# A change to a kernel

A Trainium2 kernel in Tile for eight cores. Each change is traced through the code before it is run; then its result is given, and at the end why.

## The inputs

From the reference program:

~~~python
D_MODEL = 1024
BATCH = 1
SEQ = 512
DEPTH = 1
HEAD_DIM = 64
NSA_HEADS = 6
NSA_KV_HEADS = 2
NSA_GROUP = NSA_HEADS // NSA_KV_HEADS
CMP_BLOCK = 32
CMP_STRIDE = 16
CMP_HIDDEN = 256
SLC_BLOCK = 64
SLC_TOPN = 8
WIN = 512
NSA_QB = 64
FORCE_SCORE = 1e9
DIL_PAIRS = ((128, 1), (512, 4), (2048, 16))
DIL_HPG = 2
DIL_HEADS = DIL_HPG * len(DIL_PAIRS)
DIL_QB = 128
HG_HEADS = 4
HG_DIM = 64
HG_CHUNK = 64
LB_TINY = 1e-30
D_FF = 4 * D_MODEL
PLE_DIM = 256
EPS = 1e-6
NEG = -1e30
NSA_Q_W = NSA_HEADS * HEAD_DIM
NSA_KV_W = NSA_KV_HEADS * HEAD_DIM
DIL_W = DIL_HEADS * HEAD_DIM
HG_W = HG_HEADS * HG_DIM
IN_WIDTHS = (NSA_Q_W,) + (NSA_KV_W,) * 6 + (3 * NSA_HEADS,) + (DIL_W,) * 3 + (HG_W,) * 4
IN_TOTAL = sum(IN_WIDTHS)
MIX_W = NSA_Q_W + DIL_W + HG_W
kernel_name = 'hybrid_nsa_dilated_hgrn2_parallel'
_drawn_inputs = setup_float32
def setup_float32(seed: int = 0) -> dict:
    key = jax.random.key(0)
    ks = jax.random.split(key, 18)
    f32 = jnp.float32
    def nrm(k, shape, fan_in):
        return jax.random.normal(k, shape, f32) * (fan_in ** -0.5)
    def gain(k, shape):
        return 1.0 + 0.05 * jax.random.normal(k, shape, f32)
    return {
        'x': jax.random.normal(ks[0], (BATCH, SEQ, D_MODEL), f32),
        'p': jax.random.normal(ks[1], (DEPTH, BATCH, SEQ, PLE_DIM), f32),
        'w_in': nrm(ks[2], (DEPTH, D_MODEL, IN_TOTAL), D_MODEL),
        'w_out': nrm(ks[3], (DEPTH, MIX_W, D_MODEL), MIX_W),
        'cmp_pos': 0.02 * jax.random.normal(ks[4], (DEPTH, 2, CMP_BLOCK, HEAD_DIM), f32),
        'cmp_w1': nrm(ks[5], (DEPTH, 2, CMP_BLOCK * HEAD_DIM, CMP_HIDDEN), CMP_BLOCK * HEAD_DIM),
        'cmp_w2': nrm(ks[6], (DEPTH, 2, CMP_HIDDEN, HEAD_DIM), CMP_HIDDEN),
        'hg_lb': 0.1 * jax.random.normal(ks[7], (DEPTH, HG_W), f32),
        'g_pre_mix': gain(ks[8], (DEPTH, D_MODEL)),
        'g_post_mix': gain(ks[9], (DEPTH, D_MODEL)),
        'g_pre_mlp': gain(ks[10], (DEPTH, D_MODEL)),
        'g_post_mlp': gain(ks[11], (DEPTH, D_MODEL)),
        'w_up': nrm(ks[12], (DEPTH, D_MODEL, D_FF), D_MODEL),
        'w_down': nrm(ks[13], (DEPTH, D_FF, D_MODEL), D_FF),
        'g_ple': gain(ks[14], (DEPTH, D_MODEL)),
        'w_ple_gate': nrm(ks[15], (DEPTH, D_MODEL, D_MODEL), D_MODEL),
        'w_ple_proj': nrm(ks[16], (DEPTH, PLE_DIM, D_MODEL), PLE_DIM),
    }
def setup_float32(seed=0):
    import zlib
    import numpy as np
    out = dict(_drawn_inputs(seed))
    spreads = {}
    factors = {'cmp_pos': 6.727, 'g_ple': 23.925}
    for name, (base, spread) in spreads.items():
        noise = np.random.default_rng([zlib.crc32(name.encode()), seed]).standard_normal(out[name].shape)
        drawn = base * np.exp(spread * noise) if base else spread * noise
        out[name] = jnp.asarray(drawn.astype(out[name].dtype))
    for name, factor in factors.items():
        out[name] = (out[name] * factor).astype(out[name].dtype)
    return out
def setup_inputs():
    return {k: jnp.asarray(v).astype(jnp.bfloat16) for k, v in setup_float32(0).items()}
~~~

## The kernel

This version passes the check below. Parts that the changes do not touch are left out, as marked.

~~~python
import ml_dtypes
import numpy as np
import concourse.bass as bass
from concourse import mybir
BF = mybir.dt.bfloat16
F32 = mybir.dt.float32
ALU = mybir.AluOpType
ACT = mybir.ActivationFunctionType
AX = mybir.AxisListType
G8 = [list(range(8))]
EPS = 1e-6
BIG = 1e30
NQ, NKC, NKS, NVS, NGATE = 0, 384, 640, 768, 1152
DQ, DK, DV, HQ, HF, HI, HGG = 1170, 1554, 1938, 2322, 2578, 2834, 3090
def input_shard_spec():
    eight = ("core_a", "core_b", "hbm")
    return {
        "p": (None, None, eight, None),
        "w_up": (None, None, eight),
        "w_down": (None, eight, None),
    }
def _tables():
# ... lines 23 to 65 left out
    const = np.concatenate([np.eye(128), np.full((128, 128), 1.0 / 1024), np.kron(np.eye(2), np.full((64, 64), 1.0 / 64))], 1).astype(bf)
    return nsa, small, dil, msk.reshape(128, 448).astype(bf), sh, const
def kernel(tc, ins, outs):
    nc = tc.nc
    V, S, P, T = nc.vector, nc.scalar, nc.gpsimd, nc.tensor
# ... lines 71 to 82 left out
    hgn = pid // 2
    with (
        tc.sbuf_pool(name="sb", bufs=1) as sb,
        tc.sbuf_pool(name="wk", bufs=2) as wk,
        tc.psum_pool(name="ps", bufs=1) as psp,
    ):
        S.preload_act_table_set("natural_log_exp_and_others")
        early_cm = tc.sbuf_pool(name="early", bufs=1)
        early = early_cm.__enter__()
        def ps(name, dt=F32, tag="n"):
            return psp.tile([128, 2048 // (4 if dt == F32 else 2)], dt, name=name, tag=tag, bufs={"n": 2, "t": 1, "o": 1, "c": 1, "d": 1, "h": 2}[tag])
        persist = {"const", "wup", "wdn", "eps", "send", "recvt", "gT", "xr", "pph", "gs", "xO", "whg", "wpp", "pT",
                   "wo8", "pin", "xo", "wgt", "gl"}
        cur = [early]
        def tl(shape, name, dt=BF):
            return (sb if name in persist else cur[0]).tile(shape, dt, name=name)
        def ld(out, in_, eng=None):
            (eng or nc.sync).dma_start(out=out, in_=in_)
        W = ins["w_in"][0].rearrange("(k p) c -> p k c", p=128)
        x = tl([128, 4, 1024], "x")
        xin = ins["x"][0].rearrange("(t p) d -> p t d", p=128)
        gbc = tl([128, 1024], "gbc")
        const = tl([128, 384], "const")
        gl = tl([56, 128], "gl")
        ld(x[:, 0, :], xin[:, 0, :])
        ld(gbc[:], ins["g_pre_mix"][0:1, :].to_broadcast([128, 1024]), S)
        ld(x[:, 1, :], xin[:, 1, :])
        ld(const[:], t_const[:, :], S)
        ld(x[:, 2, :], xin[:, 2, :])
        ld(x[:, 3, :], xin[:, 3, :], S)
        ident = const[:, 0:128]
        ones1k = const[:, 128:256]
        ones64 = const[:, 256:384]
        small = tl([128, 100], "small", F32)
# ... lines 117 to 128 left out
        dilm = tl([128, 768], "dilm", F32)
        xo = tl([64, 1024], "xo")
        pin = tl([64, 256], "pin")
        whg = tl([128, 8, 256], "whg")
        wo8 = tl([128, 8, 1024], "wo8")
        wup = tl([128, 8, 512], "wup")
        wdn = tl([128, 4, 1024], "wdn")
        wpp = tl([128, 2, 1024], "wpp")
        wgt = tl([128, 8, 1024], "wgt")
        wo = ins["w_out"][0]
        ld(wV[:, :, 0:64], W[:, :, bass.ds(NVS + kv * 64 + br * 256, 64)])
        ld(wV[:, :, 64:128], W[:, :, bass.ds(HI + hgn * 64, 64)])
# ... lines 141 to 148 left out
        for gi, nm_ in enumerate(["g_pre_mix", "g_post_mix", "g_pre_mlp", "g_post_mlp", "g_ple"]):
# ... lines 150 to 174 left out
        eps = tl([128, 1], "eps", F32)
# ... lines 176 to 196 left out
        zz = tl([128, 512], "zz")
        V.memset(zz[:], 0.0)
        def warm(n, src, tag):
            pw = ps("pw", tag=tag)
            for _ in range(n):
                T.matmul(pw[:], zz[:, 0:128], src, start=True, stop=True)
# ... lines 203 to 210 left out
        def x_s(t):
            junk = wk.tile([128, 1024], BF, name="junk", tag="junk")
            S.activation(junk[:], x[:, t, :], ACT.Square, accum_out=ssq[:, t:t + 1])
            S.activation(rs0[:, t:t + 1], ssq[:, t:t + 1], ACT.Ln, bias=eps[:], scale=1.0 / 1024)
            S.activation(rs0[:, t:t + 1], rs0[:, t:t + 1], ACT.Exp, scale=-0.5)
        def x_g(t):
            xgs[t] = wk.tile([128, 1024], BF, name="xg", tag="xg")
            V.tensor_tensor(xgs[t][:], x[:, t, :], gbc[:], ALU.mult)
        def x_n(t):
            xns[t] = wk.tile([128, 1024], BF, name="xn", tag="xn")
            V.tensor_scalar(xns[t][:], xgs[t][:], rs0[:, t:t + 1], None, ALU.mult)
        def x_t(t):
            pt = ps("pt", BF, "n")
            for k in range(8):
                T.transpose(pt[:, 128 * k:128 * k + 128], xns[t][:, 128 * k:128 * k + 128], ident)
            (S.copy if t == 2 else V.tensor_copy)(xT[:, :, 128 * t:128 * t + 128], pt[:].rearrange("p (k t) -> p k t", k=8))
        vt = tl([128, 4, 192], "vt")
        PV = {}
        def x_v(t):
            if t % 2 == 0:
                PV[0] = ps("pv", tag="d")
            pv = PV[0]
            for k in range(8):
                T.matmul(pv[:, 192 * (t % 2):192 * (t % 2) + 192], xT[:, k, 128 * t:128 * t + 128], wV[:, k, 0:192], start=(k == 0), stop=(k == 7))
            if t % 2 == 1:
                S.copy(vt[:, t - 1:t + 1, :].rearrange("p t f -> p (t f)"), pv[:, 0:384])
        with tc.manual_schedule(engines={mybir.EngineType.Activation, mybir.EngineType.DVE}):
            x_s(0), x_g(0), x_s(1), x_g(1), x_n(0), x_s(2), x_n(1), x_g(2), x_t(0), x_s(3), x_g(3), x_n(2), x_t(1), x_n(3), x_t(2), x_t(3)
        x_v(0), x_v(1), x_v(2), x_v(3)
# ... lines 240 to 248 left out
        P.tensor_copy(xC[:].rearrange("p k (c a) -> p (k c) a", a=16),
                      xH[:].rearrange("p k (c w a) -> p (k c) w a", w=2, a=16)[:, :, bass.ds(br, 1), :].rearrange("p k w a -> p k (w a)"))
        xO = tl([128, 8, 64], "xO")
        P.tensor_copy(xO[:], xT[:, :, bass.ds(pid * 64, 64)])
        gT = tl([128, 56], "gT")
        def gain(i, a=0, b=8):
            return gT[:, 8 * i + a:8 * i + b].unsqueeze(2).to_broadcast([128, b - a, 64])
        def proj(out, w, xx):
            for k in range(8):
                T.matmul(out, w(k), xx(k), start=(k == 0), stop=(k == 7))
        def late_loads():
            P.tensor_copy(wo8[0:1, 1, 0:1], A['kca'][0:1, 0, 0:1])
            P.tensor_copy(wo8[0:1, 3, 0:1], A['kca'][0:1, 0, 0:1])
            P.tensor_copy(wo8[64:65, 3, 0:1], A['kca'][0:1, 0, 0:1])
            P.tensor_copy(wo8[0:1, 5, 0:1], A['kca'][0:1, 0, 0:1])
            P.tensor_copy(wo8[64:65, 5, 0:1], A['kca'][0:1, 0, 0:1])
            P.tensor_copy(wo8[0:1, 7, 0:1], A['kca'][0:1, 0, 0:1])
            ld(wo8[:, 1, :], wo[192 * 1:192 * 1 + 128, :])
            ld(wo8[0:64, 2 + 1, :], wo[192 * 1 + 128:192 * 1 + 192, :])
            ld(wo8[64:128, 2 + 1, :], wo[640 + 64 * 1:704 + 64 * 1, :])
            ld(wo8[0:64, 4 + 1, :], wo[384 + 64 * 1:448 + 64 * 1, :])
            ld(wo8[64:128, 4 + 1, :], wo[512 + 64 * 1:576 + 64 * 1, :])
            ld(wo8[:, 6 + 1, :], wo[768 + 128 * 1:896 + 128 * 1, :])
        A = {}
        def cmp_a():
            pgl = ps("pgl", BF, "c")
            T.transpose(pgl[:, 0:56], gl[:], ident[0:56, 0:56])
            V.tensor_copy(gT[:], pgl[:, 0:56])
            pc = ps("pc", tag="c")
            proj(pc[:], lambda k: wcmp[:, k, :], lambda k: xT[:, k, :])
            yield
            S.copy(kcs[0:64, 0, :], pc[0:64, :])
            S.copy(kcs[64:128, 0, 0:511], pc[0:64, 1:512])
            S.copy(kcs[0:64, 1, :], pc[64:128, :])
            S.copy(kcs[64:128, 1, 0:511], pc[64:128, 1:512])
            yield
            ph = ps("ph", tag="c")
            for lp in range(16):
                T.matmul(ph[0:64, 62:63], w1s[:, lp, :], gT[:, 40 + lp:41 + lp], start=(lp == 0), stop=(lp == 15))
            for lp in range(16):
                T.matmul(ph[0:64, 0:62].rearrange("p (h n) -> p h n", h=2), w1s[:, lp, :],
                         kcs[:, :, 2 * lp:2 * lp + 16 * 30 + 1:16], start=(lp == 0), stop=(lp == 15))
            yield
            pb = tl([64, 1], "pb", F32)
            V.tensor_copy(pb[:], ph[0:64, 62:63])
            z = tl([64, 62], "z", F32)
            V.tensor_scalar(z[:], ph[0:64, 0:62], pb[:], None, ALU.add)
            ze = tl([64, 62], "ze", F32)
            S.activation(ze[:], z[:], ACT.Exp, scale=-1.0)
            yield
            V.tensor_scalar(ze[:], ze[:], 1e30, 1.0, ALU.min, ALU.add)
            V.reciprocal(ze[:], ze[:])
            hid = tl([64, 62], "hid")
            V.tensor_tensor(hid[:], z[:], ze[:], ALU.mult)
            yield
            pk = ps("pk", tag="c")
            T.matmul(pk[0:64, 0:62], w2s[:], hid[:], start=True, stop=True)
            V.tensor_copy(kcp[:, :, 0:31].rearrange("p (k r) n -> p k r n", k=2), pk[0:64, 0:62].rearrange("p (k n) -> p k n", k=2).unsqueeze(2).to_broadcast([64, 2, 4, 31]))
            kca = tl([64, 8, 32], "kca")
            with tc.collective(replica_groups=G8, shared_outs=[kca[:]], sems=1) as cc:
                (recv,) = cc.sems
                cc.remote_dma_broadcast_einops(kca[:], kcp[:], remote_sem=recv, rearrange="R p S f -> S p R f")
                cc.wait_inc(recv, 16, acquire=[kca[:]])
            A["kca"] = kca
            late_loads()
        def cmp_b():
            kca, qC = A["kca"], A["qC"]
            yield
            pcs = ps("pcs", tag="c")
            for h in range(3):
                for r in range(4):
                    T.matmul(pcs[:, 31 * h:31 * h + 31], qC[:, h, :], kca[:, r, 0:31], start=(r == 0), stop=(r == 3))
            for r in range(4):
                T.matmul(pcs[0:31, 96:160], kca[:, 4 + r, 0:31], ident[0:64, 0:64], start=(r == 0), stop=(r == 3))
            cs_ = tl([128, 3, 31], "cs_", F32)
            V.tensor_tensor(cs_[:].rearrange("p h n -> p (h n)"), pcs[:, 0:93], small[:, 0:93], ALU.add)
            vc = tl([31, 64], "vc")
            V.tensor_copy(vc[:], pcs[0:31, 96:160])
            cmx = tl([128, 3], "cmx", F32)
            V.tensor_reduce(cmx[:], cs_[:], AX.X, ALU.max)
            V.tensor_tensor(cs_[:], cs_[:], cmx[:].unsqueeze(2).to_broadcast([128, 3, 31]), ALU.subtract)
            cp = tl([128, 3, 31], "cp", F32)
            S.activation(cp[:], cs_[:], ACT.Exp)
            yield
            cden = tl([128, 3], "cden", F32)
            V.tensor_reduce(cden[:], cp[:], AX.X, ALU.add)
            V.reciprocal(cden[:], cden[:])
            V.tensor_tensor(cden[:], cden[:], A["gv"][:], ALU.mult)
            cpb = tl([128, 3, 32], "cpb")
            V.tensor_tensor(cpb[:, :, 0:31], cp[:], cden[:].unsqueeze(2).to_broadcast([128, 3, 31]), ALU.mult)
            yield
            pct = ps("pct", BF, "c")
            for h in range(3):
                T.transpose(pct[0:31, 128 * h:128 * h + 128], cpb[:, h, 0:31], ident)
            cpT = tl([31, 384], "cpT")
            V.tensor_copy(cpT[:], pct[0:31, 0:384])
            yield
            pco = ps("pco", tag="c")
            T.matmul(pco[0:64, 0:128], vc[:], cpT[:, 0:128], start=True, stop=True)
            T.matmul(pco[64:128, 0:128], vc[:], cpT[:, 128:256], start=True, stop=True)
            T.matmul(pco[0:64, 128:256], vc[:], cpT[:, 256:384], start=True, stop=True)
            S.copy(send[:, :, 64:80], pco[:, 0:128].rearrange("p (s a) -> p s a", a=16))
            V.tensor_copy(send[0:64, :, 80:96], pco[0:64, 128:256].rearrange("p (s a) -> p s a", a=16))
        kT = tl([64, 512], "kT")
        k0T = tl([64, 512], "k0T")
        qT = tl([64, 3, 256], "qT")
        def nsa_q():
            pq = ps("pq")
            proj(pq[:, 0:256], lambda k: wq[:, k, 0:128], lambda k: xH[:, k, :])
            proj(pq[0:64, 256:512], lambda k: wq[:, k, 128:192], lambda k: xH[:, k, :])
            yield
# ... lines 360 to 388 left out
        U = {}
        def nsa_s(u):
# ... lines 391 to 394 left out
            ss = wk.tile([128, 512], F32, name="ss", tag="ss", bufs=3)
            mx = wk.tile([128, 1], F32, name="mx", tag="mx", bufs=6)
            V.tensor_tensor_reduce(ss[:, 0:nk], pS[:, 0:nk], nm[:, h, off:off + nk], 1.0, -3e38, ALU.add, ALU.max, mx[:])
            nmx = wk.tile([128, 1], F32, name="nmx", tag="nmx", bufs=6)
            V.tensor_scalar(nmx[:], mx[:], -1.0, None, ALU.mult)
            pr = wk.tile([128, 512], BF, name="pr", tag="pr", bufs=4)
            den = wk.tile([128, 1], F32, name="den", tag="den", bufs=6)
            S.activation(pr[:, 0:nk], ss[:, 0:nk], ACT.Exp, bias=nmx[:], accum_out=den[:])
            U[u] = (pr, den)
        def nsa_n(u):
            i, h = units[u]
            nk = 256 * (i + 1)
            pr, den = U[u]
            V.reciprocal(den[:], den[:])
            dg = wk.tile([128, 128], BF, name="dg", tag="dg", bufs=3)
            V.tensor_scalar(dg[:], ident, den[:], A["gsel"][:, i, h:h + 1], ALU.mult, ALU.mult)
            U[u] = (pr, dg)
        def nsa_t(u):
            i, h = units[u]
            nk = 256 * (i + 1)
            pr, dg = U[u]
            ptp = ps("ptp", tag="t")
            for kt in range(nk // 128):
                T.matmul(ptp[:, 128 * kt:128 * kt + 128], pr[:, 128 * kt:128 * kt + 128], dg[:], start=True, stop=True)
            prT = wk.tile([128, 512], BF, name="prT", tag="prT", bufs=4)
            S.copy(prT[:, 0:nk], ptp[:, 0:nk])
            U[u] = prT
        def nsa_pv(u):
            i, h = units[u]
            nk = 256 * (i + 1)
            if "oab" not in A:
                A["oab"] = ps("oab", tag="o")
            oab = A["oab"]
            od = oab[64 * h:64 * h + 64, 128 * i:128 * i + 128] if h < 2 else oab[0:64, 256 + 128 * i:384 + 128 * i]
            for kt in range(nk // 128):
                T.matmul(od, vt[:, kt, 0:64], U[u][:, 128 * kt:128 * kt + 128], start=(kt == 0), stop=(kt == nk // 128 - 1))
# ... lines 431 to 510 left out
        def hg_b():
# ... lines 512 to 524 left out
            for b in range(4):
# ... lines 526 to 531 left out
                else:
                    pac = wk.tile([128, 448], BF, name="pac", tag="pac")
# ... lines 534 to 549 left out
        def dil():
# ... lines 551 to 564 left out
            pS0 = ps("pS0", tag="d")
            T.matmul(pS0[:], dq[:, 0, :], k0T[:], start=True, stop=True)
            V.tensor_tensor_reduce(sd[:, 0:512], pS0[:], dilm[:, 0:512], 1.0, -3e38, ALU.add, ALU.max, dm[:, 0:1])
            yield
            pS1 = ps("pS1", tag="d")
            for g in range(2):
                T.matmul(pS1[:, 128 * g:128 * g + 128], dq[:, 1 + g, :], dk[:, g, :], start=True, stop=True)
            segs = [(0, 512), (512, 640), (640, 768)]
            for g, (a, e) in enumerate(segs[1:]):
                V.tensor_tensor_reduce(sd[:, a:e], pS1[:, 128 * g:128 * g + 128], dilm[:, a:e], 1.0, -3e38, ALU.add, ALU.max, dm[:, g + 1:g + 2])
            yield "pdv"
            pdv = ps("pdv", tag="d")
            proj(pdv[:, 0:128], lambda k: xD[:, k, :], lambda k: wV[:, k, 192:320])
            dv = tl([128, 2, 64], "dv")
            S.copy(dv[:].rearrange("p a b -> p (a b)"), pdv[:, 0:128])
            ndm = tl([128, 1], "ndm", F32)
            V.tensor_reduce(ndm[:], dm[:, 0:3], AX.X, ALU.max, negate=True)
            dden = tl([128, 1], "dden", F32)
            dp = tl([128, 768], "dp")
            S.activation(dp[:], sd[:], ACT.Exp, bias=ndm[:], accum_out=dden[:])
            yield
            V.reciprocal(dden[:], dden[:])
            V.tensor_scalar(dp[:], dp[:], dden[:], None, ALU.mult)
            yield
            pdt = ps("pdt", BF, "d")
            for i in range(6):
                T.transpose(pdt[:, 128 * i:128 * i + 128], dp[:, 128 * i:128 * i + 128], ident)
            dpT = tl([128, 768], "dpT")
            S.copy(dpT[:, 0:384], pdt[:, 0:384])
            V.tensor_copy(dpT[:, 384:768], pdt[:, 384:768])
            yield
            pdo = ps("pdo", tag="d")
            for kt in range(4):
                T.matmul(pdo[0:64, 0:128], vt[:, kt, 128:192], dpT[:, 128 * kt:128 * kt + 128], start=(kt == 0), stop=(kt == 3))
            T.matmul(pdo[64:128, 0:128], dv[:, 0, :], dpT[:, 512:640], start=True, stop=True)
            T.matmul(pdo[64:128, 128:256], dv[:, 1, :], dpT[:, 640:768], start=True, stop=True)
            S.copy(send[:, :, 96:112], pdo[:, 0:128].rearrange("p (s a) -> p s a", a=16))
            V.tensor_copy(send[64:128, :, 80:96], pdo[64:128, 128:256].rearrange("p (s a) -> p s a", a=16))
        xr = tl([128, 8, 64], "xr")
        pT = tl([128, 2, 64], "pT")
        pph = tl([128, 512], "pph", F32)
        gs = tl([128, 128], "gs", F32)
        def own():
            yield
            pxo = ps("pxo", BF, "t")
            for k in range(8):
                T.transpose(pxo[:, 64 * k:64 * k + 64], xo[:, 128 * k:128 * k + 128], ident[0:64, 0:64])
            S.copy(xr[:].rearrange("p k t -> p (k t)"), pxo[:, 0:512])
            ppt = ps("ppt", BF, "t")
            for k in range(2):
                T.transpose(ppt[:, 64 * k:64 * k + 64], pin[:, 128 * k:128 * k + 128], ident[0:64, 0:64])
            S.copy(pT[:].rearrange("p k t -> p (k t)"), ppt[:, 0:128])
            ppp = ps("ppp")
            for m in range(8):
                for k in range(2):
                    T.matmul(ppp[:, 64 * m:64 * m + 64], wpp[:, k, 128 * m:128 * m + 128], pT[:, k, :], start=(k == 0), stop=(k == 1))
            S.mul(pph[:], ppp[:], 0.5)
            pgg = ps("pgg")
            for n in range(2):
                proj(pgg[:, 64 * n:64 * n + 64], lambda k: whg[:, k, 128 * n:128 * n + 128], lambda k: xO[:, k, :])
            S.activation(gs[:], pgg[:, 0:128], ACT.Exp, scale=-1.0)
            V.tensor_scalar(gs[:], gs[:], 1e18, 1.0, ALU.min, ALU.add)
            S.activation(gs[:], gs[:], ACT.Ln)
            S.activation(gs[:], gs[:], ACT.Exp, scale=-1.0)
            V.tensor_tensor(gs[:], gs[:], pgg[:, 0:128], ALU.mult)
        def run(*gens):
            gens = list(gens)
            while gens:
                for g in list(gens):
                    try:
                        next(g)
                    except StopIteration:
                        gens.remove(g)
        def chain(*fs):
            for f in fs:
                yield from f()
# ... lines 641 to 648 left out
        G = {"o": own(), "d": dil(), "h": hg_b(), "c": cmp_b(), "n": ng}
        with tc.manual_schedule(engines={mybir.EngineType.PE}):
            for s in "ddhnnhdnhdnnhhccdnnhhddnnnhdchcchho":
                next(G[s], None)
            run(G["o"])
        for s in G:
            run(G[s])
        recvt = tl([128, 8, 176], "recvt")
        with tc.collective(replica_groups=G8, shared_outs=[recvt[:]], sems=1) as cc:
            (rsem,) = cc.sems
            cc.remote_dma_broadcast_einops(recvt[:], send[:], remote_sem=rsem, rearrange="R p S f -> S p R f")
            cc.wait_inc(rsem, 16, acquire=[recvt[:]])
        early_cm.__exit__(None, None, None)
        late_cm = tc.sbuf_pool(name="late", bufs=1, reuse_waits="tile")
        cur[0] = late_cm.__enter__()
        hnA = tl([128, 8, 512], "hnA")
        def gated(dst, src, dep):
            P.tensor_copy(dst[0:1, 0, 0:1], dep)
            ld(dst[:], src)
        gated(wup, ins["w_up"][0].rearrange("(k p) c -> p k c", p=128), recvt[0:1, 0, 0:1])
        gated(wdn, ins["w_down"][0].rearrange("(k p) c -> p k c", p=128), recvt[0:1, 0, 0:1])
        hs4 = tl([128, 2, 64], "hs4", F32)
        V.tensor_reduce(hs4[:], recvt[:].rearrange("p (q r) f -> p q f r", q=2)[:, :, 112:176, :], AX.X, ALU.add)
        hsq = tl([128, 128], "hsq")
        hsf = hs4[:].rearrange("p n t -> p (n t)")
        S.activation(hsq[:], hsf, ACT.Square)
        rv = recvt[:].rearrange("p (k b h) f -> p k b h f", k=2, b=2)
        oT = tl([128, 2, 2, 32], "oT")
        oX = tl([128, 2, 64], "oX")
        oXn = oX[0:64].rearrange("p k (h a) -> p k h a", h=2)
        for (dst, pr_, c0, c1) in ((oT[:], 128, 0, 64), (oXn, 64, 32, 80)):
            V.tensor_tensor(dst, rv[0:pr_, :, 0, :, c0:c0 + 32], rv[0:pr_, :, 1, :, c0:c0 + 32], ALU.add)
            for k in range(2):
                dk_ = dst[:, k].rearrange("p h (b a) -> p h b a", b=2)
                V.tensor_tensor(dk_, dk_, rv[0:pr_, k, :, :, c1:c1 + 16].rearrange("p b h a -> p h b a"), ALU.add)
        oD = tl([128, 2, 16, 4], "oD")
        dvw = recvt[:].rearrange("p (h j) f -> p h j f", h=2)
        for h in range(2):
            P.tensor_copy(oD[:, h], dvw[:, h, :, 96:112].rearrange("p j a -> p a j"))
            P.tensor_copy(oX[64:128, h, :].rearrange("p (a j) -> p a j", j=4), dvw[64:128, h, :, 80:96].rearrange("p j a -> p a j"))
        phn = ps("phn", tag="c")
        T.matmul(phn[:, 0:128], ones64, hsq[:], start=True, stop=True)
        hr = tl([128, 128], "hr", F32)
        S.activation(hr[:], phn[:, 0:128], ACT.Ln, bias=eps[:])
        S.activation(hr[:], hr[:], ACT.Exp, scale=-0.5)
        V.tensor_tensor(hsf, hsf, gs[:], ALU.mult)
        oH = tl([128, 2, 64], "oH")
        V.tensor_tensor(oH[:].rearrange("p n t -> p (n t)"), hsf, hr[:], ALU.mult)
        tiles = []
        for k in range(2):
            tiles.append((k, oT[:, k].rearrange("p h a -> p (h a)")))
        for k in range(2):
            tiles.append((2 + k, oX[:, k, :]))
        for k in range(2):
            tiles.append((4 + k, oD[:, k].rearrange("p a j -> p (a j)")))
        for k in range(2):
            tiles.append((6 + k, oH[:, k, :]))
        pm = ps("pm")
        for m in range(8):
            for i, (wi, o) in enumerate(tiles):
                T.matmul(pm[:, 64 * m:64 * m + 64], wo8[:, wi, 128 * m:128 * m + 128], o, start=(i == 0), stop=(i == 7))
        def rstd_of(src, nm_):
            sq = tl([128, 512], nm_ + "sq")
            S.activation(sq[:], src, ACT.Square)
            pn = ps("pn", tag="c")
            for k in range(8):
                T.matmul(pn[:, 0:64], ones1k, sq[:, 64 * k:64 * k + 64], start=(k == 0), stop=(k == 7))
            r = tl([128, 64], nm_ + "r", F32)
            S.activation(r[:], pn[:, 0:64], ACT.Ln, bias=eps[:])
            S.activation(r[:], r[:], ACT.Exp, scale=-0.5)
            return r[:].unsqueeze(1).to_broadcast([128, 8, 64])
        def v3(ap):
            return ap.rearrange("p (k t) -> p k t", k=8)
        def post_norm(pm_, gi, res, nm_):
            r = rstd_of(pm_[:], nm_)
            a = tl([128, 512], nm_ + "a", F32)
            V.tensor_tensor(v3(a[:]), v3(pm_[:]), gain(gi), ALU.mult)
            V.tensor_tensor(v3(a[:]), v3(a[:]), r, ALU.mult)
            h = tl([128, 512], nm_ + "h", F32)
            V.tensor_tensor(h[:], a[:], res, ALU.add)
            return h
        def pre_norm(h, gi, nm_):
            r = rstd_of(h[:], nm_)
            a = tl([128, 512], nm_ + "a", F32)
            V.tensor_tensor(v3(a[:]), v3(h[:]), gain(gi), ALU.mult)
            o = tl([128, 512], nm_ + "o")
            V.tensor_tensor(v3(o[:]), v3(a[:]), r, ALU.mult)
            return o
        h1 = post_norm(pm, 1, xr[:].rearrange("p k t -> p (k t)"), "n1")
        hn = pre_norm(h1, 2, "n2")
        with tc.collective(replica_groups=G8, shared_outs=[hnA[:]], sems=1) as cc:
            (rsem,) = cc.sems
            cc.remote_dma_broadcast_einops(hnA[:], hn[:], remote_sem=rsem, repeat="R p f -> S p R f")
            cc.wait_inc(rsem, 16, acquire=[hnA[:]])
        gated(wgt, ins["w_ple_gate"][0].rearrange("(k p) c -> p k c", p=128), hnA[0:1, 0, 0:1])
        u = tl([128, 4, 512], "u")
        for m in range(4):
            pu = ps("pu", tag="nnhh"[m])
            for k in range(8):
                T.matmul(pu[:].rearrange("p (r t) -> p r t", r=8), wup[:, k, 128 * m:128 * m + 128],
                         hnA[:, :, 64 * k:64 * k + 64], start=(k == 0), stop=(k == 7))
            ru = wk.tile([128, 512], F32, name="ru", tag="ru")
            S.activation(ru[:], pu[:], ACT.Relu)
            V.tensor_tensor(u[:, m, :], ru[:], ru[:], ALU.mult)
        ys = tl([128, 8, 512], "ys")
        for m in range(8):
            py = ps("py", tag="tnnh"[m % 4])
            for k in range(4):
                T.matmul(py[:], wdn[:, k, 128 * m:128 * m + 128], u[:, k, :], start=(k == 0), stop=(k == 3))
            dst = ys[:, :, 64 * m:64 * m + 64]
            src = py[:].rearrange("p (s t) -> p s t", s=8)
            if m % 2 == 0:
                S.copy(dst, src)
            else:
                V.tensor_copy(dst, src)
        yr = tl([128, 8, 512], "yr")
        with tc.collective(replica_groups=G8, shared_outs=[yr[:]], sems=1) as cc:
            (rsem,) = cc.sems
            cc.remote_dma_broadcast_einops(yr[:], ys[:], remote_sem=rsem, rearrange="R p S f -> S p R f")
            cc.wait_inc(rsem, 16, acquire=[yr[:]])
        pys = ps("pys", tag="o")
        for r in range(8):
            T.matmul(pys[:], ident, yr[:, r, :], start=(r == 0), stop=(r == 7))
        h2 = post_norm(pys, 3, h1[:], "n3")
        hg2 = pre_norm(h2, 4, "n4")
        hp = tl([128, 512], "hp", F32)
        P.tensor_tensor(hp[:], h2[:], pph[:], ALU.add)
        pz = ps("pz")
        for m in range(8):
            for k in range(8):
                T.matmul(pz[:, 64 * m:64 * m + 64], wgt[:, k, 128 * m:128 * m + 128], hg2[:, 64 * k:64 * k + 64],
                         start=(k == 0), stop=(k == 7))
        th = tl([128, 512], "th", F32)
        S.activation(th[:], pz[:], ACT.Tanh, scale=0.5)
        V.tensor_tensor(th[:], th[:], pph[:], ALU.mult)
        ob = tl([128, 512], "ob")
        V.tensor_tensor(ob[:], th[:], hp[:], ALU.add)
        pot = ps("pot", BF, "t")
        for m in range(8):
            T.transpose(pot[0:64, 128 * m:128 * m + 128], ob[:, 64 * m:64 * m + 64], ident)
        of = tl([64, 1024], "of")
        S.copy(of[:, 0:512], pot[0:64, 0:512])
        V.tensor_copy(of[:, 512:1024], pot[0:64, 512:1024])
        oA = tl([64, 8, 1024], "oA")
        with tc.collective(replica_groups=G8, shared_outs=[oA[:]], sems=1) as cc:
            (rsem,) = cc.sems
            cc.remote_dma_broadcast_einops(oA[:], of[:], remote_sem=rsem, repeat="R p f -> S p R f")
            cc.wait_inc(rsem, 16, acquire=[oA[:]])
        nc.sync.dma_start(out=outs[0][0].rearrange("(r t) d -> t r d", t=64), in_=oA[:])
        late_cm.__exit__(None, None, None)
~~~

## The check

Each version is built for the chip and then run in the instruction-level simulator with its race detector on. The run must end, and the outputs must be finite and agree with the reference within bounds. A version can fail by a data race, a semaphore race, a deadlock, NaN or inf, wrong values, a read of memory that it has not written, or a refusal by the build. The simulator fills memory that was never written with NaN and refuses most reads of bytes that still belong to an earlier tile. Tile gives a tile its slot at its first write; tiles of one tag take their slots in the order in which the code first writes them, while other ready work may be reordered; a deadlock over slots is found when the kernel is built.

## Change 1, to the kernel above

~~~diff
--- before.py
+++ after.py
@@ -92,7 +92,7 @@
         def ps(name, dt=F32, tag="n"):
             return psp.tile([128, 2048 // (4 if dt == F32 else 2)], dt, name=name, tag=tag, bufs={"n": 2, "t": 1, "o": 1, "c": 1, "d": 1, "h": 2}[tag])
         persist = {"const", "wup", "wdn", "eps", "send", "recvt", "gT", "xr", "pph", "gs", "xO", "whg", "wpp", "pT",
-                   "wo8", "pin", "xo", "wgt", "gl"}
+                   "wo8", "xg2", "g12", "g34", "pin", "xo", "wgt", "gl"}
         cur = [early]
         def tl(shape, name, dt=BF):
             return (sb if name in persist else cur[0]).tile(shape, dt, name=name)
@@ -270,6 +270,9 @@
             ld(wo8[64:128, 4 + 1, :], wo[512 + 64 * 1:576 + 64 * 1, :])
             ld(wo8[:, 6 + 1, :], wo[768 + 128 * 1:896 + 128 * 1, :])
         A = {}
+        def late_up():
+            P.tensor_copy(wup[0:1, 0, 0:1], A["kca"][0:1, 0, 0:1])
+            ld(wup[:], ins["w_up"][0].rearrange("(k p) c -> p k c", p=128))
         def cmp_a():
             pgl = ps("pgl", BF, "c")
             T.transpose(pgl[:, 0:56], gl[:], ident[0:56, 0:56])
@@ -311,6 +314,7 @@
                 cc.wait_inc(recv, 16, acquire=[kca[:]])
             A["kca"] = kca
             late_loads()
+            late_up()
         def cmp_b():
             kca, qC = A["kca"], A["qC"]
             yield
@@ -601,15 +605,29 @@
             S.copy(send[:, :, 96:112], pdo[:, 0:128].rearrange("p (s a) -> p s a", a=16))
             V.tensor_copy(send[64:128, :, 80:96], pdo[64:128, 128:256].rearrange("p (s a) -> p s a", a=16))
         xr = tl([128, 8, 64], "xr")
+        g12 = tl([128, 8], "g12", F32)
+        g34 = tl([128, 8], "g34", F32)
+        xg2 = tl([128, 8, 64], "xg2", F32)
         pT = tl([128, 2, 64], "pT")
         pph = tl([128, 512], "pph", F32)
         gs = tl([128, 128], "gs", F32)
         def own():
             yield
+            pgg = ps("pgg")
+            for n in range(2):
+                proj(pgg[:, 64 * n:64 * n + 64], lambda k: whg[:, k, 128 * n:128 * n + 128], lambda k: xO[:, k, :])
+            S.activation(gs[:], pgg[:, 0:128], ACT.Exp, scale=-1.0)
+            V.tensor_scalar(gs[:], gs[:], 1e18, 1.0, ALU.min, ALU.add)
+            S.activation(gs[:], gs[:], ACT.Ln)
+            S.activation(gs[:], gs[:], ACT.Exp, scale=-1.0)
+            V.tensor_tensor(gs[:], gs[:], pgg[:, 0:128], ALU.mult)
             pxo = ps("pxo", BF, "t")
             for k in range(8):
                 T.transpose(pxo[:, 64 * k:64 * k + 64], xo[:, 128 * k:128 * k + 128], ident[0:64, 0:64])
             S.copy(xr[:].rearrange("p k t -> p (k t)"), pxo[:, 0:512])
+            V.tensor_tensor(g12[:], gT[:, 8:16], gT[:, 16:24], ALU.mult)
+            V.tensor_tensor(g34[:], gT[:, 24:32], gT[:, 32:40], ALU.mult)
+            P.tensor_tensor(xg2[:], xr[:], gain(2), ALU.mult)
             ppt = ps("ppt", BF, "t")
             for k in range(2):
                 T.transpose(ppt[:, 64 * k:64 * k + 64], pin[:, 128 * k:128 * k + 128], ident[0:64, 0:64])
@@ -619,14 +637,6 @@
                 for k in range(2):
                     T.matmul(ppp[:, 64 * m:64 * m + 64], wpp[:, k, 128 * m:128 * m + 128], pT[:, k, :], start=(k == 0), stop=(k == 1))
             S.mul(pph[:], ppp[:], 0.5)
-            pgg = ps("pgg")
-            for n in range(2):
-                proj(pgg[:, 64 * n:64 * n + 64], lambda k: whg[:, k, 128 * n:128 * n + 128], lambda k: xO[:, k, :])
-            S.activation(gs[:], pgg[:, 0:128], ACT.Exp, scale=-1.0)
-            V.tensor_scalar(gs[:], gs[:], 1e18, 1.0, ALU.min, ALU.add)
-            S.activation(gs[:], gs[:], ACT.Ln)
-            S.activation(gs[:], gs[:], ACT.Exp, scale=-1.0)
-            V.tensor_tensor(gs[:], gs[:], pgg[:, 0:128], ALU.mult)
         def run(*gens):
             gens = list(gens)
             while gens:
@@ -665,8 +675,7 @@
         def gated(dst, src, dep):
             P.tensor_copy(dst[0:1, 0, 0:1], dep)
             ld(dst[:], src)
-        gated(wup, ins["w_up"][0].rearrange("(k p) c -> p k c", p=128), recvt[0:1, 0, 0:1])
-        gated(wdn, ins["w_down"][0].rearrange("(k p) c -> p k c", p=128), recvt[0:1, 0, 0:1])
+        gated(wgt, ins["w_ple_gate"][0].rearrange("(k p) c -> p k c", p=128), recvt[0:1, 0, 0:1])
         hs4 = tl([128, 2, 64], "hs4", F32)
         V.tensor_reduce(hs4[:], recvt[:].rearrange("p (q r) f -> p q f r", q=2)[:, :, 112:176, :], AX.X, ALU.add)
         hsq = tl([128, 128], "hsq")
@@ -694,105 +703,151 @@
         V.tensor_tensor(hsf, hsf, gs[:], ALU.mult)
         oH = tl([128, 2, 64], "oH")
         V.tensor_tensor(oH[:].rearrange("p n t -> p (n t)"), hsf, hr[:], ALU.mult)
-        tiles = []
-        for k in range(2):
-            tiles.append((k, oT[:, k].rearrange("p h a -> p (h a)")))
-        for k in range(2):
-            tiles.append((2 + k, oX[:, k, :]))
-        for k in range(2):
-            tiles.append((4 + k, oD[:, k].rearrange("p a j -> p (a j)")))
-        for k in range(2):
-            tiles.append((6 + k, oH[:, k, :]))
         pm = ps("pm")
-        for m in range(8):
+        T.matmul(pm[:], zz[:, 0:128], zz[:], start=True, stop=False)
+        tiles = [(0, oT[:, 0].rearrange("p h a -> p (h a)")), (1, oT[:, 1].rearrange("p h a -> p (h a)"))]
+        tiles += [(2, oX[:, 0, :]), (3, oX[:, 1, :])]
+        tiles += [(4, oD[:, 0].rearrange("p a j -> p (a j)")), (5, oD[:, 1].rearrange("p a j -> p (a j)"))]
+        tiles += [(6, oH[:, 0, :]), (7, oH[:, 1, :])]
+        with tc.manual_schedule(engines={mybir.EngineType.PE}):
             for i, (wi, o) in enumerate(tiles):
-                T.matmul(pm[:, 64 * m:64 * m + 64], wo8[:, wi, 128 * m:128 * m + 128], o, start=(i == 0), stop=(i == 7))
-        def rstd_of(src, nm_):
+                for m in range(8):
+                    T.matmul(pm[:, 64 * m:64 * m + 64], wo8[:, wi, 128 * m:128 * m + 128], o, start=False, stop=(i == 7))
+        def v3(ap):
+            return ap.rearrange("p (k t) -> p k t", t=64)
+        def bc(ap, n=8):
+            return ap.unsqueeze(1).to_broadcast([128, n, 64])
+        def gb(g, a=0, n=8):
+            return g[:, a:a + n].unsqueeze(2).to_broadcast([128, n, 64])
+        def sumsq(parts, nm_):
             sq = tl([128, 512], nm_ + "sq")
-            S.activation(sq[:], src, ACT.Square)
             pn = ps("pn", tag="c")
-            for k in range(8):
-                T.matmul(pn[:, 0:64], ones1k, sq[:, 64 * k:64 * k + 64], start=(k == 0), stop=(k == 7))
-            r = tl([128, 64], nm_ + "r", F32)
-            S.activation(r[:], pn[:, 0:64], ACT.Ln, bias=eps[:])
-            S.activation(r[:], r[:], ACT.Exp, scale=-0.5)
-            return r[:].unsqueeze(1).to_broadcast([128, 8, 64])
-        def v3(ap):
-            return ap.rearrange("p (k t) -> p k t", k=8)
-        def post_norm(pm_, gi, res, nm_):
-            r = rstd_of(pm_[:], nm_)
-            a = tl([128, 512], nm_ + "a", F32)
-            V.tensor_tensor(v3(a[:]), v3(pm_[:]), gain(gi), ALU.mult)
-            V.tensor_tensor(v3(a[:]), v3(a[:]), r, ALU.mult)
-            h = tl([128, 512], nm_ + "h", F32)
-            V.tensor_tensor(h[:], a[:], res, ALU.add)
-            return h
-        def pre_norm(h, gi, nm_):
-            r = rstd_of(h[:], nm_)
-            a = tl([128, 512], nm_ + "a", F32)
-            V.tensor_tensor(v3(a[:]), v3(h[:]), gain(gi), ALU.mult)
-            o = tl([128, 512], nm_ + "o")
-            V.tensor_tensor(v3(o[:]), v3(a[:]), r, ALU.mult)
-            return o
-        h1 = post_norm(pm, 1, xr[:].rearrange("p k t -> p (k t)"), "n1")
-        hn = pre_norm(h1, 2, "n2")
-        with tc.collective(replica_groups=G8, shared_outs=[hnA[:]], sems=1) as cc:
-            (rsem,) = cc.sems
-            cc.remote_dma_broadcast_einops(hnA[:], hn[:], remote_sem=rsem, repeat="R p f -> S p R f")
-            cc.wait_inc(rsem, 16, acquire=[hnA[:]])
-        gated(wgt, ins["w_ple_gate"][0].rearrange("(k p) c -> p k c", p=128), hnA[0:1, 0, 0:1])
-        u = tl([128, 4, 512], "u")
-        for m in range(4):
-            pu = ps("pu", tag="nnhh"[m])
-            for k in range(8):
-                T.matmul(pu[:].rearrange("p (r t) -> p r t", r=8), wup[:, k, 128 * m:128 * m + 128],
-                         hnA[:, :, 64 * k:64 * k + 64], start=(k == 0), stop=(k == 7))
-            ru = wk.tile([128, 512], F32, name="ru", tag="ru")
-            S.activation(ru[:], pu[:], ACT.Relu)
-            V.tensor_tensor(u[:, m, :], ru[:], ru[:], ALU.mult)
-        ys = tl([128, 8, 512], "ys")
-        for m in range(8):
-            py = ps("py", tag="tnnh"[m % 4])
-            for k in range(4):
-                T.matmul(py[:], wdn[:, k, 128 * m:128 * m + 128], u[:, k, :], start=(k == 0), stop=(k == 3))
-            dst = ys[:, :, 64 * m:64 * m + 64]
-            src = py[:].rearrange("p (s t) -> p s t", s=8)
-            if m % 2 == 0:
-                S.copy(dst, src)
-            else:
-                V.tensor_copy(dst, src)
-        yr = tl([128, 8, 512], "yr")
-        with tc.collective(replica_groups=G8, shared_outs=[yr[:]], sems=1) as cc:
-            (rsem,) = cc.sems
-            cc.remote_dma_broadcast_einops(yr[:], ys[:], remote_sem=rsem, rearrange="R p S f -> S p R f")
-            cc.wait_inc(rsem, 16, acquire=[yr[:]])
-        pys = ps("pys", tag="o")
-        for r in range(8):
-            T.matmul(pys[:], ident, yr[:, r, :], start=(r == 0), stop=(r == 7))
-        h2 = post_norm(pys, 3, h1[:], "n3")
-        hg2 = pre_norm(h2, 4, "n4")
+            k0 = 0
+            for src in parts:
+                n = src.shape[-1] // 64
+                S.activation(sq[:, 64 * k0:64 * (k0 + n)], src, ACT.Square)
+                for k in range(k0, k0 + n):
+                    T.matmul(pn[:, 0:64], ones1k, sq[:, 64 * k:64 * k + 64], start=(k == 0), stop=(k == 7))
+                k0 += n
+            return pn
+        def small_t(nm_):
+            return tl([128, 64], nm_, F32)
+        pn1 = sumsq([pm[:]], "n1")
+        r1 = small_t("r1")
+        S.activation(r1[:], pn1[:, 0:64], ACT.Ln, bias=eps[:])
+        S.activation(r1[:], r1[:], ACT.Exp, scale=-0.5)
+        a12 = tl([128, 512], "a12", F32)
+        V.tensor_tensor(v3(a12[:]), v3(pm[:]), gb(g12), ALU.mult)
+        hn = tl([128, 512], "hn")
+        hnAs = [tl([128, 8, 256], "hnA%d" % q) for q in range(2)]
+        for q in range(2):
+            c = slice(256 * q, 256 * q + 256)
+            V.tensor_tensor(v3(a12[:, c]), v3(a12[:, c]), bc(r1[:], 4), ALU.mult)
+            V.tensor_tensor(v3(hn[:, c]), v3(a12[:, c]), xg2[:, 4 * q:4 * q + 4, :], ALU.add)
+            with tc.collective(replica_groups=G8, shared_outs=[hnAs[q][:]], sems=1) as cc:
+                (rsem,) = cc.sems
+                cc.remote_dma_broadcast_einops(hnAs[q][:], hn[:, c], remote_sem=rsem, repeat="R p f -> S p R f")
+                cc.wait_inc(rsem, 16, acquire=[hnAs[q][:]])
+        gated(wdn, ins["w_down"][0].rearrange("(k p) c -> p k c", p=128), hnAs[1][0:1, 0, 0:1])
+        h1 = tl([128, 512], "h1", F32)
+        V.tensor_tensor(v3(h1[:]), v3(pm[:]), gb(gT, 8), ALU.mult)
+        V.tensor_tensor(v3(h1[:]), v3(h1[:]), bc(r1[:]), ALU.mult)
+        V.tensor_tensor(v3(h1[:]), v3(h1[:]), xr[:], ALU.add)
+        hg4 = tl([128, 512], "hg4")
+        V.tensor_tensor(v3(hg4[:]), v3(h1[:]), gb(gT, 32), ALU.mult)
+        pn2 = sumsq([h1[:]], "n2")
+        l2, r2s, r2q = small_t("l2"), small_t("r2s"), small_t("r2q")
+        S.activation(l2[:], pn2[:, 0:64], ACT.Ln, bias=eps[:])
+        S.activation(r2s[:], l2[:], ACT.Exp, scale=-1.0)
+        S.activation(r2q[:], l2[:], ACT.Exp, scale=-2.0)
         hp = tl([128, 512], "hp", F32)
-        P.tensor_tensor(hp[:], h2[:], pph[:], ALU.add)
-        pz = ps("pz")
+        P.tensor_tensor(hp[:], h1[:], pph[:], ALU.add)
+        p1 = ps("p1")
         for m in range(8):
             for k in range(8):
-                T.matmul(pz[:, 64 * m:64 * m + 64], wgt[:, k, 128 * m:128 * m + 128], hg2[:, 64 * k:64 * k + 64],
-                         start=(k == 0), stop=(k == 7))
+                T.matmul(p1[:, 64 * m:64 * m + 64], wgt[:, k, 128 * m:128 * m + 128], hg4[:, 64 * k:64 * k + 64], start=(k == 0), stop=(k == 7))
+        z1 = tl([128, 512], "z1", F32)
+        S.copy(z1[:], p1[:])
+        u = tl([128, 4, 512], "u")
+        pus = [ps("pu", tag="nnhh"[m]) for m in range(4)]
+        with tc.manual_schedule(engines={mybir.EngineType.PE}):
+            for q in range(2):
+                for m in range(4):
+                    for k in range(4):
+                        T.matmul(pus[m][:].rearrange("p (r t) -> p r t", r=8), wup[:, 4 * q + k, 128 * m:128 * m + 128],
+                                 hnAs[q][:, :, 64 * k:64 * k + 64], start=(q == 0 and k == 0), stop=(q == 1 and k == 3))
+        for m in range(4):
+            ru = wk.tile([128, 512], F32, name="ru", tag="ru")
+            S.activation(ru[:], pus[m][:], ACT.Relu)
+            V.tensor_tensor(u[:, m, :], ru[:], ru[:], ALU.mult)
+        yrs = []
+        for q in range(2):
+            ys = tl([128, 8, 256], "ys%d" % q)
+            for mm in range(4):
+                m = 4 * q + mm
+                py = ps("py", tag="todtodto"[m])
+                for k in range(4):
+                    T.matmul(py[:], wdn[:, k, 128 * m:128 * m + 128], u[:, k, :], start=(k == 0), stop=(k == 3))
+                dst = ys[:, :, 64 * mm:64 * mm + 64]
+                src = py[:].rearrange("p (s t) -> p s t", s=8)
+                (S.copy if mm % 2 == 0 else V.tensor_copy)(dst, src)
+            yr = tl([128, 8, 256], "yr%d" % q)
+            with tc.collective(replica_groups=G8, shared_outs=[yr[:]], sems=1) as cc:
+                (rsem,) = cc.sems
+                cc.remote_dma_broadcast_einops(yr[:], ys[:], remote_sem=rsem, rearrange="R p S f -> S p R f")
+                cc.wait_inc(rsem, 16, acquire=[yr[:]])
+            yrs.append(yr)
+        warm(6, ys[:, 0:2, :], "d")
+        p2 = ps("p2")
+        T.matmul(p2[:], zz[:, 0:128], zz[:], start=True, stop=False)
+        yg = tl([128, 512], "yg")
+        y3 = tl([128, 512], "y3", F32)
+        pyss = []
+        for q in range(2):
+            pys = ps("pys", tag="h")
+            for r in range(8):
+                T.matmul(pys[:, 0:256], ident, yrs[q][:, r, :], start=(r == 0), stop=(r == 7))
+            pyss.append(pys)
+            V.tensor_tensor(v3(yg[:, 256 * q:256 * q + 256]), v3(pys[:, 0:256]), gb(g34, 4 * q, 4), ALU.mult)
+            for k in range(4 * q, 4 * q + 4):
+                for m in range(8):
+                    T.matmul(p2[:, 64 * m:64 * m + 64], wgt[:, k, 128 * m:128 * m + 128], yg[:, 64 * k:64 * k + 64], start=False, stop=(k == 7))
+            V.tensor_tensor(v3(y3[:, 256 * q:256 * q + 256]), v3(pys[:, 0:256]), gb(gT, 24 + 4 * q, 4), ALU.mult)
+        pn3 = sumsq([pyss[0][:, 0:256], pyss[1][:, 0:256]], "n3")
+        r3 = small_t("r3")
+        V.tensor_tensor(r3[:], pn3[:, 0:64], r2q[:], ALU.mult)
+        S.activation(r3[:], r3[:], ACT.Ln, bias=eps[:])
+        S.activation(r3[:], r3[:], ACT.Exp, scale=-0.5)
+        V.tensor_tensor(r3[:], r3[:], r2s[:], ALU.mult)
+        V.tensor_tensor(v3(y3[:]), v3(y3[:]), bc(r3[:]), ALU.mult)
+        h2 = tl([128, 512], "h2", F32)
+        V.tensor_tensor(h2[:], y3[:], h1[:], ALU.add)
+        pn4 = sumsq([h2[:]], "n4")
+        r4 = small_t("r4")
+        S.activation(r4[:], pn4[:, 0:64], ACT.Ln, bias=eps[:])
+        S.activation(r4[:], r4[:], ACT.Exp, scale=-0.5)
+        P.tensor_tensor(hp[:], hp[:], y3[:], ALU.add)
+        z = tl([128, 512], "z_", F32)
+        V.tensor_tensor(v3(z[:]), v3(p2[:]), bc(r3[:]), ALU.mult)
+        V.tensor_tensor(z[:], z[:], z1[:], ALU.add)
+        ob = tl([128, 512], "ob")
         th = tl([128, 512], "th", F32)
-        S.activation(th[:], pz[:], ACT.Tanh, scale=0.5)
-        V.tensor_tensor(th[:], th[:], pph[:], ALU.mult)
-        ob = tl([128, 512], "ob")
-        V.tensor_tensor(ob[:], th[:], hp[:], ALU.add)
-        pot = ps("pot", BF, "t")
-        for m in range(8):
-            T.transpose(pot[0:64, 128 * m:128 * m + 128], ob[:, 64 * m:64 * m + 64], ident)
-        of = tl([64, 1024], "of")
-        S.copy(of[:, 0:512], pot[0:64, 0:512])
-        V.tensor_copy(of[:, 512:1024], pot[0:64, 512:1024])
-        oA = tl([64, 8, 1024], "oA")
-        with tc.collective(replica_groups=G8, shared_outs=[oA[:]], sems=1) as cc:
-            (rsem,) = cc.sems
-            cc.remote_dma_broadcast_einops(oA[:], of[:], remote_sem=rsem, repeat="R p f -> S p R f")
-            cc.wait_inc(rsem, 16, acquire=[oA[:]])
-        nc.sync.dma_start(out=outs[0][0].rearrange("(r t) d -> t r d", t=64), in_=oA[:])
+        oAs = [tl([64, 8, 512], "oA%d" % q) for q in range(2)]
+        outv = outs[0][0].rearrange("(r t) d -> t r d", t=64)
+        for q in range(2):
+            c = slice(256 * q, 256 * q + 256)
+            V.tensor_tensor(v3(z[:, c]), v3(z[:, c]), bc(r4[:], 4), ALU.mult)
+            S.activation(th[:, c], z[:, c], ACT.Tanh, scale=0.5)
+            V.tensor_tensor(th[:, c], th[:, c], pph[:, c], ALU.mult)
+            V.tensor_tensor(ob[:, c], th[:, c], hp[:, c], ALU.add)
+            pot = ps("pot", BF, "td"[q])
+            for m in range(4):
+                T.transpose(pot[0:64, 128 * m:128 * m + 128], ob[:, 256 * q + 64 * m:256 * q + 64 * m + 64], ident)
+            of = tl([64, 512], "of%d" % q)
+            S.copy(of[:], pot[0:64, 0:512])
+            with tc.collective(replica_groups=G8, shared_outs=[oAs[q][:]], sems=1) as cc:
+                (rsem,) = cc.sems
+                cc.remote_dma_broadcast_einops(oAs[q][:], of[:], remote_sem=rsem, repeat="R p f -> S p R f")
+                cc.wait_inc(rsem, 16, acquire=[oAs[q][:]])
+            nc.sync.dma_start(out=outv[:, :, 512 * q:512 * q + 512], in_=oAs[q][:])
         late_cm.__exit__(None, None, None)
~~~

### Trace

1. Diff, in order.
 - `persist` gains `xg2`, `g12`, `g34`.
 - `late_up` loads `wup` after the `kca` collective.
 - `own()` moves the `pgg` block first and adds `g12`, `g34` and `xg2`.
 - `gated(wup)` and `gated(wdn)` after `recvt` are replaced by `gated(wgt)`. `wdn` is now gated on `hnAs[1]`.
 - `pm` is opened by a matmul on `zz`, then accumulates with `start=False`.
 - The norms are rewritten around `sumsq` (tag `c`).
 - Three collectives are split in halves: `hnAs`, `yrs`, `oAs`.
 - The MLP uses `pus` (tags n, n, h, h) and `py` (tags t, o, d).
 - `warm(6, ys[:, 0:2, :], "d")` is called late.
 - `p2` (tag n) is also opened by `zz`.
 - The gate is split into `z1` plus `p2`.

2. Early load of `wup`. `P.tensor_copy(wup[0:1, 0, 0:1], A["kca"][0:1, 0, 0:1])` follows `A["kca"] = kca`, and `late_up` is defined before `cmp_a` runs. `wup` lies in `sb`, 8 KiB, and the DMA overwrites the touched element after a tracked write. Closed.

3. `own()`. `gT` is written in `cmp_a`, and `xr` by `S.copy` just before its reader. `P.tensor_tensor(xg2[:], xr[:], gain(2), ALU.mult)` has SBUF operands only, legal for GpSimd, which has no PSUM access. `gs` reads `pgg` in the same sequence as before. All three new names are persistent, so their late readers find them. Closed.

4. Algebra. `hn = pm*g1*g2*r1 + xr*g2`, which is h1·g2 without its rstd. Relu squared is homogeneous of degree two, so the true y is r2² times the computed y. `r2q = exp(-2 l2)` is r2⁴, scaling the mean square before `Ln` adds eps; `r2s = exp(-l2)` is r2², multiplied in afterwards. The gate is wgt·(h1·g4) plus r3·wgt·(y·g3·g4), times r4. `hp` gets `h1 + pph`, then `y3` after its scaling by `r3`. Values agree if the accumulators start at zero.

5. PSUM accumulation. `T.matmul(pm[:], zz[:, 0:128], zz[:], start=True, stop=False)` covers 512 fp32 columns, one bank, and all quadrants. The Trainium skill's PSUM page says such a first matmul clears the bits and overwrites, and later matmuls add. First trip i=0, m=0 adds to columns 0 to 63; middle i=4, m=3 adds to 192 to 255; last i=7, m=7 adds to 448 to 511. No second `start=True` enters that bank during the group. `p2` works likewise, while `pys` is in tag `h`. The bits close; the contents of `zz` remain to be traced.

6. PSUM slots. `pm` and `p1` take the two `n` slots. `pus[0]` waits for `pm`, whose last reader is the h1 multiplication; `pus[1]` waits for `p1`, read by `z1`. Neither reader needs `pus`. `pus[2]` and `pus[3]` take the two `h` slots. The `py` tags t, o, d each have one slot, freed by a copy that depends on no later `py`. `p2` waits on a `ru` activation. No cycle through PSUM.

7. Who owns `zz` in the late phase? `zz = tl([128, 512], "zz")` runs under `cur = [early]`, and `tl` picks `sb` only for a name in `persist`. The old set lacks `zz`, and the new one adds only `xg2`, `g12` and `g34`. So `zz` is an early tile of 1 KiB per partition. `early_cm.__exit__` comes before the late pool opens with `reuse_waits="tile"`. In the old printed code every late matmul uses `wo8`, `ones64`, `ones1k`, `ident` and such, never `zz`. The changed code reads `zz` after the exit in three places: opening `pm`, inside `warm`, and opening `p2`.

8. What does that do to slots? A tile's release depends on all its accessors, so the release of `zz` now also waits for the late matmuls. The late pool occupies the space the early pool gave up, and a late tile over an early one waits for that tile's release. The last `zz` readers are `warm`, whose moving operand is `ys1`, and the matmul opening `p2`. `ys1` itself depends on `u`, `hnAs`, `hn` and `a12`.

9. Would an upstream late tile lie over `zz`? Late bytes per partition in code order, `hnA` apart: about 2.25 KiB for hs4 to oH; n1sq, r1, a12 and hn 4.25; hnAs 8; h1 through z1 about 8.75; u 4; ys0, yr0, ys1 and yr1 4 each. That is about 39 KiB by `yr1`. Ahead of `zz`, early holds x 8 KiB, gbc 2, small 0.4, `wV` at least 5, `dilm` 3, and the weights declared in left-out lines (`wq`, `wcmp`, `w1s`, masks). The exact offset cannot be formed, but it plausibly falls among u, ys and yr. If `ys1` or a tile that it depends on sits there, its first write waits for the release of `zz`, the release waits for `warm`, and `warm` waits for `ys1`. That is a closed circle over slots. If only tiles after `warm` sit there, no circle forms.

10. Could the release ignore the late readers? Then nothing protects the bytes, and `pm` or `p2` would start from another late tile's contents. That would be a stale read rather than a stall. The printed dataflow rule makes release depend on every accessor, which favours the stall.

11. Remaining places. `hnAs[q]` is [128, 8, 256], matching `hn[:, c]` repeated eight times. `wup[:, 4*q+k]` covers k-tiles 0 to 7 over the two halves. `ys` half q takes m = 4q to 4q+3, and `yr` returns [128, 256] per rank. `oAs` halves write output columns 0 to 511 and 512 to 1023. `wdn` and `wgt` are both loaded before use through tracked writes. These close. Late space is close to the old total, so no capacity question arises.

12. Forecast. The arithmetic and collectives hold together. The fault is the use of `zz` after its pool has closed. With release bound to all accessors, the expected first sign is a cycle over late slots found at build. A read of another tile's bytes is the second possibility, and a fortunate layout is the remaining chance.

Verdict before the run: it deadlocks (chance of passing: 9 in 100).

### Result

The version deadlocked.

~~~text
concourse.bass_interp.DeadlockException: Deadlock detected!
Core 0, ins I-1029, BassTilePoolBoundary (release boundary of pool early) from kernel.py::671 deadlocked waiting for instruction I-1368, InstMatmult from kernel.py::202 to complete in instruction I-1029
Core 0, ins I-1029, BassTilePoolBoundary (release boundary of pool early) from kernel.py::671 deadlocked waiting for instruction I-1370, InstMatmult from kernel.py::202 to complete in instruction I-1029
Core 0, ins I-1029, BassTilePoolBoundary (release boundary of pool early) from kernel.py::671 deadlocked waiting for instruction I-1375, InstMatmult from kernel.py::802 to complete in instruction I-1029
Core 0, ins I-1029, BassTilePoolBoundary (release boundary of pool early) from kernel.py::671 deadlocked waiting for instruction I-1579, BassTileRelease from test.py::544 to start in instruction I-1029
Core 0, ins I-1030, BassTilePoolBoundary (alloc boundary of pool late)
~~~

## Why change 1 failed

Another version passed the same check. Against the failing version:

~~~diff
--- before.py
+++ after.py
@@ -92,7 +92,7 @@
         def ps(name, dt=F32, tag="n"):
             return psp.tile([128, 2048 // (4 if dt == F32 else 2)], dt, name=name, tag=tag, bufs={"n": 2, "t": 1, "o": 1, "c": 1, "d": 1, "h": 2}[tag])
         persist = {"const", "wup", "wdn", "eps", "send", "recvt", "gT", "xr", "pph", "gs", "xO", "whg", "wpp", "pT",
-                   "wo8", "xg2", "g12", "g34", "pin", "xo", "wgt", "gl"}
+                   "wo8", "xg2", "zz", "g12", "g34", "pin", "xo", "wgt", "gl"}
         cur = [early]
         def tl(shape, name, dt=BF):
             return (sb if name in persist else cur[0]).tile(shape, dt, name=name)
@@ -671,7 +671,6 @@
         early_cm.__exit__(None, None, None)
         late_cm = tc.sbuf_pool(name="late", bufs=1, reuse_waits="tile")
         cur[0] = late_cm.__enter__()
-        hnA = tl([128, 8, 512], "hnA")
         def gated(dst, src, dep):
             P.tensor_copy(dst[0:1, 0, 0:1], dep)
             ld(dst[:], src)
@@ -712,7 +711,7 @@
         with tc.manual_schedule(engines={mybir.EngineType.PE}):
             for i, (wi, o) in enumerate(tiles):
                 for m in range(8):
-                    T.matmul(pm[:, 64 * m:64 * m + 64], wo8[:, wi, 128 * m:128 * m + 128], o, start=False, stop=(i == 7))
+                    T.matmul(pm[:, 64 * m:64 * m + 64], wo8[:, wi, 128 * m:128 * m + 128], o, start=False, stop=(i == 7 and m == 7))
         def v3(ap):
             return ap.rearrange("p (k t) -> p k t", t=64)
         def bc(ap, n=8):
@@ -811,7 +810,7 @@
             V.tensor_tensor(v3(yg[:, 256 * q:256 * q + 256]), v3(pys[:, 0:256]), gb(g34, 4 * q, 4), ALU.mult)
             for k in range(4 * q, 4 * q + 4):
                 for m in range(8):
-                    T.matmul(p2[:, 64 * m:64 * m + 64], wgt[:, k, 128 * m:128 * m + 128], yg[:, 64 * k:64 * k + 64], start=False, stop=(k == 7))
+                    T.matmul(p2[:, 64 * m:64 * m + 64], wgt[:, k, 128 * m:128 * m + 128], yg[:, 64 * k:64 * k + 64], start=False, stop=(k == 7 and m == 7))
             V.tensor_tensor(v3(y3[:, 256 * q:256 * q + 256]), v3(pys[:, 0:256]), gb(gT, 24 + 4 * q, 4), ALU.mult)
         pn3 = sumsq([pyss[0][:, 0:256], pyss[1][:, 0:256]], "n3")
         r3 = small_t("r3")
~~~

`zz = tl([128, 512], "zz")` is not in the failing `persist`, so it lives in pool `early`. After `early_cm.__exit__` the change reads it again in three places: the matmul opening `pm`, `warm(6, ys[:, 0:2, :], "d")`, and the matmul opening `p2`. The message shows I-1029, the release boundary of `early`, waiting for I-1368 and I-1370 at line 202, for I-1375 at line 802 and for a tile release, I-1579. Counting the printed lines, 202 is the matmul inside `warm`, 802 is the matmul opening `p2`, and 671 is `early_cm.__exit__`.

Those `warm` matmuls stream `ys1`, a tile of pool `late`. Next printed is I-1030, the alloc boundary of `late`, whose wait is cut off; likely it waits for I-1029. So `early` cannot close until `warm` runs, `warm` needs `ys1`, and `ys1` needs space behind `early`. The deciding rule, which the message shows, is that a pool's release boundary also waits for accessors of its tiles written after the pool's exit.

Adding `"zz"` to `persist` moves it into `sb`, which stays open throughout. That cures the cycle; it does not merely silence a check. The same diff drops `hnA`, which the failing version neither writes nor reads, and narrows two `stop` flags; neither edit is an access of `zz`. In the kernel before the change no printed line after the exit reads `zz`.

On a chip. The build stops while the instructions are being ordered, so no program exists and nothing reaches a chip.

The trace in hindsight. The forecast was right. Step 7 decided it, by tracing which pool owns `zz`, and step 8 named the two late readers that the message lists. In step 9 "about 39 KiB by `yr1`" leaves out `hnA`, 8 KiB, and even so holds only before that tile: 2.25 + 4.25 + 8 + 8.75 + 4 + 12 is 39.25 KiB, and with `yr1` it is 43.25; with `hnA` counted they are 47.25 and 51.25. Step 9 also made the circle depend on an unprinted offset, partly a guess from left-out declarations; the message names whole-pool boundaries, and being cut off it does not show whether the offset matters. The result settles step 10's doubt: the release did count the late readers, so no stale read came first. The passing version bears out the arithmetic of step 4 in the simulator, and the accumulation of step 5 with `stop` set only on the last matmul of each group; the failing version's wider `stop` flags were never run.

To carry over. When a change adds a read of an existing tile, find the pool that holds it and check that the read stands before that pool's exit; a late read whose other operand lives in the pool reusing the space can close a circle.
